# A change to a kernel

A Trainium2 kernel in Tile for eight cores. Each change is traced through the code before it is run; then its result is given, and at the end why.

## The inputs

From the reference program:

~~~python
D_MODEL = 1024
BATCH = 1
SEQ = 1024
DEPTH = 1
HEAD_DIM = 64
DSA_HEADS = 8
DIFF_HEADS = 4
DIFF_DIM = 64
IDX_HEADS = 8
IDX_DIM = 64
TOPK_MAX = 256
D_FF = 4 * D_MODEL
ROPE_THETA = 10000.0
EPS = 1e-6
Q_BLOCK = 128
NEG = -1e30
DSA_W = DSA_HEADS * HEAD_DIM
DIFF_W = DIFF_HEADS * 2 * DIFF_DIM
MIX_W = DSA_W + DIFF_W
IN_SIZES = (DSA_W, DSA_W, DSA_W,
            IDX_HEADS * IDX_DIM, IDX_DIM, IDX_HEADS,
            DIFF_W, DIFF_W, DIFF_W)
IN_COLS = int(sum(IN_SIZES))
SPLIT_POINTS = tuple(int(v) for v in np.cumsum(IN_SIZES)[:-1])
kernel_name = "hybrid_dsa_diffattn_sandwich_block"
f32 = jnp.float32
_drawn_inputs = setup_float32
def setup_float32(seed: int = 0) -> dict:
    key = jax.random.key(0)
    ks = jax.random.split(key, 16)
    nrm = jax.random.normal
    x = nrm(ks[0], (BATCH, SEQ, D_MODEL), f32)
    w_in = nrm(ks[1], (DEPTH, D_MODEL, IN_COLS), f32) * D_MODEL ** -0.5
    w_out = nrm(ks[2], (DEPTH, MIX_W, D_MODEL), f32) * MIX_W ** -0.5
    w_up = nrm(ks[3], (DEPTH, D_MODEL, D_FF), f32) * D_MODEL ** -0.5
    w_down = nrm(ks[4], (DEPTH, D_FF, D_MODEL), f32) * D_FF ** -0.5
    g_pre_mix = 1.0 + 0.02 * nrm(ks[5], (DEPTH, D_MODEL), f32)
    g_post_mix = 1.0 + 0.02 * nrm(ks[6], (DEPTH, D_MODEL), f32)
    g_pre_mlp = 1.0 + 0.02 * nrm(ks[7], (DEPTH, D_MODEL), f32)
    g_post_mlp = 1.0 + 0.02 * nrm(ks[8], (DEPTH, D_MODEL), f32)
    g_diff_sub = 1.0 + 0.02 * nrm(ks[9], (DEPTH, 2 * DIFF_DIM), f32)
    lambda_q1 = 0.1 * nrm(ks[10], (DEPTH, DIFF_DIM), f32)
    lambda_k1 = 0.1 * nrm(ks[11], (DEPTH, DIFF_DIM), f32)
    lambda_q2 = 0.1 * nrm(ks[12], (DEPTH, DIFF_DIM), f32)
    lambda_k2 = 0.1 * nrm(ks[13], (DEPTH, DIFF_DIM), f32)
    return {"x": x, "w_in": w_in, "w_out": w_out, "w_up": w_up, "w_down": w_down,
            "g_pre_mix": g_pre_mix, "g_post_mix": g_post_mix,
            "g_pre_mlp": g_pre_mlp, "g_post_mlp": g_post_mlp,
            "g_diff_sub": g_diff_sub,
            "lambda_q1": lambda_q1, "lambda_k1": lambda_k1,
            "lambda_q2": lambda_q2, "lambda_k2": lambda_k2}
def setup_float32(seed=0):
    import zlib
    import numpy as np
    out = dict(_drawn_inputs(seed))
    spreads = {}
    factors = {'g_post_mix': 3.651,
     'g_pre_mlp': 13.243,
     'g_post_mlp': 19.133,
     'g_diff_sub': 3.414,
     'lambda_q1': 8.0,
     'lambda_q2': 2.841}
    for name, (base, spread) in spreads.items():
        noise = np.random.default_rng([zlib.crc32(name.encode()), seed]).standard_normal(out[name].shape)
        drawn = base * np.exp(spread * noise) if base else spread * noise
        out[name] = __import__('jax').numpy.asarray(drawn.astype(out[name].dtype))
    for name, factor in factors.items():
        out[name] = (out[name] * factor).astype(out[name].dtype)
    return out
def setup_inputs():
    return {k: jnp.asarray(v).astype(jnp.bfloat16) for k, v in setup_float32(0).items()}
~~~

## The kernel

This version passes the check below.

~~~python
import math
import ml_dtypes
import numpy as np
import concourse.bass as bass
import concourse.tile as tile
from concourse import mybir
from concourse.replica_groups import get_cc_xor_peer_info
BF = mybir.dt.bfloat16
F32 = mybir.dt.float32
F16 = mybir.dt.float16
ALU = mybir.AluOpType
ACTF = mybir.ActivationFunctionType
AX = mybir.AxisListType
S = 1024
D = 1024
OQA, OKA, OVA, OQI, OKI, OWI, OQD, OKD, OVD = 0, 512, 1024, 1536, 2048, 2112, 2120, 2632, 3144
TOPK = 256
NROUND = 13
SAFE = (60.0 * 8.0) ** 2
EPS = 1e-6
BIGM = 1e30
BIGC = 30000.0
NNEAR, NFAR = 4, 4
GROUPS = [list(range(8))]
def input_shard_spec():
    return {}
def _consts():
    bf = ml_dtypes.bfloat16
    inv = 1.0 / (10000.0 ** (np.arange(0, 64, 2, dtype=np.float32) / 64))
    ang = np.arange(S, dtype=np.float32)[:, None] * inv[None, :]
    cos, sin = np.cos(ang), np.sin(ang)
    cs = np.stack([np.tile(cos, (1, 4)), np.tile(sin, (1, 4))], 1)
    csn = np.concatenate([cos, cos, -sin, sin], 1)
    rot = np.zeros((128, 128), np.float32)
    for b in range(2):
        for d in range(32):
            rot[64 * b + d, 64 * b + d + 32] = -1.0
            rot[64 * b + d + 32, 64 * b + d] = 1.0
    pos = np.arange(128)[None, :] * 8 + np.arange(8)[:, None]
    caus = np.where(np.arange(S)[None, None, :] <= pos[:, :, None], 0.0, -BIGC)
    cs_k = cs.reshape(8, 128, 2, 128).transpose(1, 0, 2, 3)
    cs_o = csn.reshape(128, 8, 128).transpose(1, 0, 2)
    idn = np.stack([np.eye(128), rot.T], 1)
    c = {"csk": cs_k, "cso": cs_o, "caus": caus, "idn": idn}
    return {k: np.ascontiguousarray(v).astype(bf) for k, v in c.items()}
def kernel(tc: tile.TileContext, ins: dict, outs: list) -> None:
    nc = tc.nc
    out = outs[0]
    C = {k: nc.inline_tensor(v, name=k + "_const") for k, v in _consts().items()}
    pid = nc.partition_id()
    x = ins["x"][0]
    w_in = ins["w_in"][0].rearrange("(k p) c -> p k c", p=128)
    w_out = ins["w_out"][0].rearrange("(k p) c -> p k c", p=128)
    w_up = ins["w_up"][0].rearrange("(k p) c -> p k c", p=128)
    w_down = ins["w_down"][0].rearrange("(k p) c -> p k c", p=128)
    ld = nc.sync.dma_start
    lda = nc.scalar.dma_start
    ldp = nc.gpsimd.dma_start
    V, A, P, G = nc.vector, nc.scalar, nc.tensor, nc.gpsimd
    from contextlib import ExitStack
    es = ExitStack()
    with es:
        cst = es.enter_context(tc.sbuf_pool(name="cst", bufs=1))
        big = es.enter_context(tc.sbuf_pool(name="big", bufs=1))
        ps = es.enter_context(tc.psum_pool(name="ps", bufs=1))
        KB = 1024
        def T(name, shape, dt, kb):
            return big.tile(shape, dt, name=name, offset=int(kb * KB))
        def psA(name, dt=F32, n=1024):
            return ps.tile([128, n], dt, name=name, tag="A", bufs=2)
        def after(inst, prev):
            tc.add_manual_dep(inst.ins, prev.ins.name, mybir.DependencyInfo(mybir.DependencyClass.NoSync, mybir.DependencyReason.DATA), reason="order")
        ring = [[0, 1, 2, 3], 0]
        def psB(name, dt=F32, n=512, slot=None):
            if slot is None:
                slot = ring[0][ring[1] % len(ring[0])]
                ring[1] += 1
            return ps.tile([128, n], dt, name=name, tag=f"B{slot}", bufs=1)
        PTs = T("PT", [128, 2, 8, 2, 4, 128], BF, 96)
        PT = [PTs[:, g] for g in range(2)]
        for g in range(2):
            for kb in range(1, 8):
                G.memset(PT[g][:, kb, :, :, 0 : 16 * kb], 0.0)
        idn = cst.tile([128, 2, 128], BF, name="idn")
        ld(out=idn[:], in_=C["idn"][:])
        ident, rotT = idn[:, 0, :], idn[:, 1, :]
        g2 = cst.tile([17, 128], BF, name="g2")
        lda(out=g2[0:8, :], in_=ins["g_pre_mix"][0].rearrange("(k p) -> k p", p=128))
        lda(out=g2[8:16, :], in_=ins["g_pre_mlp"][0].rearrange("(k p) -> k p", p=128))
        lda(out=g2[16:17, :], in_=ins["g_diff_sub"][0:1, :])
        xs = [T(f"x{t}", [128, D], BF, 2 * t) for t in range(8)]
        wki = T("wki", [128, 8, 72], BF, 40)
        for t in range(8):
            ld(out=xs[t][:], in_=x[128 * t : 128 * t + 128, :])
        ld(out=wki[:], in_=w_in[:, :, OKI : OKI + 72])
        xo = cst.tile([128, D], BF, name="xo")
        ld(out=xo[:], in_=x.rearrange("(i r) d -> i r d", r=8)[:, bass.ds(pid, 1), :])
        csk = [T(f"csk{hf}", [128, 4, 2, 128], BF, 64 + 2 * hf) for hf in range(2)]
        ld(out=csk[0][:], in_=C["csk"][:, 0:4])
        wqi = T("wqi", [128, 8, 512], BF, 32)
        ld(out=wqi[:], in_=w_in[:, :, OQI : OQI + 512])
        ld(out=csk[1][:], in_=C["csk"][:, 4:8])
        wkv = T("wkv", [128, 8, 256], BF, 42)
        for j, off in enumerate((OKA, OKD)):
            ld(out=wkv[:, :, 64 * j : 64 * j + 64], in_=w_in[:, :, bass.ds(pid * 64 + off, 64)])
        cson = cst.tile([128, 128], BF, name="cson")
        ld(out=cson[:], in_=C["cso"][bass.ds(pid, 1), :, :])
        for j, off in enumerate((OVA, OVD)):
            ld(out=wkv[:, :, 128 + 64 * j : 192 + 64 * j], in_=w_in[:, :, bass.ds(pid * 64 + off, 64)])
        caus = cst.tile([128, S], BF, name="caus")
        ld(out=caus[:], in_=C["caus"][bass.ds(pid, 1), :, :])
        cauz = cst.tile([128, S], BF, name="cauz")
        V.tensor_scalar(out=cauz[:], in0=caus[:], scalar1=0.5 * BIGC, scalar2=4.0, op0=ALU.add, op1=ALU.mult)
        wqs = []
        for a, off in enumerate((OQA, OQD)):
            w = T(f"wq{a}", [128, 8, 512], BF, 8 * a)
            ld(out=w[:], in_=w_in[:, :, off : off + 512])
            wqs.append(w)
        lmb = cst.tile([128, 4, 64], BF, name="lmb")
        for j, n in enumerate(("lambda_q1", "lambda_k1", "lambda_q2", "lambda_k2")):
            ld(out=lmb[:, j, :], in_=ins[n][0:1, :].to_broadcast([128, 64]))
        gpm = cst.tile([128, D], BF, name="gpm")
        gpl = cst.tile([128, D], BF, name="gpl")
        gpq = cst.tile([128, D], BF, name="gpq")
        for t, n in ((gpm, "g_post_mix"), (gpq, "g_pre_mlp"), (gpl, "g_post_mlp")):
            ld(out=t[:], in_=ins[n][0:1, :].to_broadcast([128, D]))
        ones = cst.tile([128, 128], BF, name="ones")
        V.memset(ones[:], 1.0)
        pad = cst.tile([128, 1], F32, name="pad")
        for _ in range(18):
            V.memset(pad[:], 0.0)
        mhalf = cst.tile([128, 8], F32, name="mhalf")
        V.memset(mhalf[:], -0.5)
        def rsqrt(dst, ms):
            G.tensor_tensor(out=dst, in0=ms, in1=mhalf[:, 0 : ms.shape[-1]], op=ALU.pow)
        def rsqrt_eps(dst, ms):
            V.tensor_scalar(out=ms, in0=ms, scalar1=EPS, scalar2=None, op0=ALU.add)
            rsqrt(dst, ms)
        jks = []
        def mean_sq(dst, src, n, w=None):
            w = w or src.shape[-1]
            jk = T(f"junk{len(jks)}", [128, w], BF, 82)
            jks.append(jk)
            return A.activation(out=jk[:], in_=src, func=ACTF.Square, scale=float(n) ** -0.5, accum_out=dst)
        pe_order = ExitStack()
        pe_order.enter_context(tc.manual_schedule(engines={mybir.EngineType.PE, mybir.EngineType.Pool}))
        def warm(n, slot=None):
            pw_ = psB("warm", slot=slot)
            for _ in range(n):
                P.matmul(pw_[:], lhsT=ones[:], rhs=xo[:, 0:512], start=True, stop=True)
        pw0 = psB("warm0")
        for _ in range(92):
            P.matmul(pw0[:, 0:64], lhsT=ones[:], rhs=ones[:, 0:64], start=True, stop=True)
        def warm_a(n):
            pw_ = psA("warma")
            for _ in range(n):
                P.matmul(pw_[:, 0:512], lhsT=ones[:], rhs=xo[:, 0:512], start=True, stop=True)
        pg = psB("pg", BF)
        P.transpose(out=pg[:, 0:17], in_=g2[:], identity=ident[0:17, 0:17])
        gT = cst.tile([128, 17], F32, name="gT")
        V.tensor_copy(out=gT[:], in_=pg[:, 0:17])
        ssk = cst.tile([128, 8], F32, name="ssk")
        rk = cst.tile([128, 8], F32, name="rk")
        hT = T("hT", [128, 8, S], BF, 16)
        csr = T("csr", [128, 2, S], BF, 84)
        def xt(hf, ks):
            for k in ks:
                pt = psA("pt", BF, 512) if k % 4 == 3 else psB("pt", BF)
                for j in range(4):
                    P.transpose(out=pt[:, 128 * j : 128 * j + 128], in_=xs[4 * hf + j][:, 128 * k : 128 * k + 128], identity=ident)
                dst = hT[:, k, 512 * hf : 512 * hf + 512]
                V.tensor_scalar(out=dst, in0=pt[:], scalar1=gT[:, k : k + 1], scalar2=None, op0=ALU.mult)
        sqs = []
        wkd = T("wkd", [128, 8, 2, 64], BF, 46)
        for hf in range(2):
            for j in range(4):
                sqs.append(mean_sq(ssk[:, 4 * hf + j : 4 * hf + j + 1], xs[4 * hf + j][:], D))
            rsqrt_eps(rk[:, 4 * hf : 4 * hf + 4], ssk[:, 4 * hf : 4 * hf + 4])
            if hf == 0:
                for kk in range(2):
                    G.tensor_copy(out=wkd[:, 4 * kk : 4 * kk + 4], in_=wki[:, 4 * kk : 4 * kk + 4, 0:64].unsqueeze(2).to_broadcast([128, 4, 2, 64]))
        csr_act = [None, None]
        def csr_half(hf):
            dr = T(f"dr{hf}", [128, 4, 128], BF, 92 + hf)
            for j in range(4):
                V.tensor_scalar(out=dr[:, j, :], in0=ident, scalar1=rk[:, 4 * hf + j : 4 * hf + j + 1], scalar2=None, op0=ALU.mult)
            pc = psA("pc")
            for a in range(2):
                for j in range(4):
                    P.matmul(pc[:, 512 * a + 128 * j : 512 * a + 128 * j + 128], lhsT=csk[hf][:, j, a, :], rhs=dr[:, j, :], start=True, stop=True)
            csr_act[hf] = A.activation(out=csr[:, :, 512 * hf : 512 * hf + 512], in_=pc[:].rearrange("p (a s) -> p a s", a=2), func=ACTF.Copy)
        rix = [0]
        raws = []
        def rope_t(dst, raw_ps, hf):
            i = rix[0] % 3
            rix[0] += 1
            raw = T(f"raw{rix[0]}", [128, 512], BF, 70.5 + 3 * i)
            t1 = T(f"rt1{rix[0]}", [128, 512], BF, 71.5 + 3 * i)
            t2 = T(f"rt2{rix[0]}", [128, 512], BF, 72.5 + 3 * i)
            sl = slice(512 * hf, 512 * hf + 512)
            raw_act = A.activation(out=raw[:], in_=raw_ps, func=ACTF.Copy)
            after(raw_act, sqs[7])
            raws.append(raw_act)
            def finish(slot=None, pool=False):
                rp = psA("rot")[:, 0:512] if pool else psB("rot", slot=slot)[:]
                P.matmul(rp, lhsT=rotT, rhs=raw[:], start=True, stop=True)
                if pool:
                    rs_ = T("rots", [128, 512], BF, 68)
                    A.activation(out=rs_[:], in_=rp, func=ACTF.Copy)
                    rp = rs_[:]
                E = G if pool else V
                E.tensor_tensor(out=t1[:], in0=raw[:], in1=csr[:, 0, sl], op=ALU.mult)
                E.tensor_tensor(out=t2[:], in0=rp, in1=csr[:, 1, sl], op=ALU.mult)
                E.tensor_tensor(out=dst, in0=t1[:], in1=t2[:], op=ALU.add)
            return finish
        class Gather:
            def __init__(self, *dsts):
                self.cm = tc.collective(replica_groups=GROUPS, shared_outs=[d[:] for d in dsts], sems=len(dsts))
                self.cc = self.cm.__enter__()
                self.left = len(dsts)
                self.pend = []
            def send(self, dst, src):
                sem = self.cc.sems[len(self.pend)]
                self.pend.append((dst, sem, self.cc.remote_dma_broadcast_einops(dst[:], src[:], remote_sem=sem, repeat="R p f -> S p R f")))
            def wait(self, i):
                dst, sem, inc = self.pend[i]
                self.cc.wait_inc(sem, inc, acquire=[dst[:]])
                self.left -= 1
                if not self.left:
                    self.cm.__exit__(None, None, None)
        VW = 522
        kvK = [T(f"kvK{h}", [128, 8, 512], BF, 128 + 8 * h) for h in range(2)]
        kvV = [T(f"kvV{h}", [128, 8, VW], BF, 144 + 8.25 * h) for h in range(2)]
        km = [T(f"km{h}", [128, 512], BF, 48 + h) for h in range(2)]
        vm = [T(f"vm{h}", [128, VW], BF, 50 + 1.25 * h) for h in range(2)]
        kiT = T("kiT", [128, S], BF, 80)
        def k_mm(pk, hf, ks):
            for k in ks:
                P.matmul(pk, lhsT=wkv[:, k, 0:128], rhs=hT[:, k, 512 * hf : 512 * hf + 512], start=(k == 0), stop=(k == 7))
        def ki_mm(pk, hf, k):
            P.matmul(pk, lhsT=wkd[:, k, :, :].rearrange("p a c -> p (a c)"), rhs=hT[:, k, 512 * hf : 512 * hf + 512], start=(k == 0), stop=(k == 7))
        vmv = [v[:, 0:520].rearrange("p (t a d) -> p t a d", t=4, a=2) for v in vm]
        def vproj(t):
            for k in range(8):
                P.matmul(pvs[t][:, 128 * (t % 4) : 128 * (t % 4) + 128], lhsT=hT[:, k, 128 * t : 128 * t + 128], rhs=wkv[:, k, 128:256], start=(k == 0), stop=(k == 7))
        def vstore(t):
            A.activation(out=vmv[t // 4][:, t % 4, :, 0:64], in_=pvs[t][:, 128 * (t % 4) : 128 * (t % 4) + 128].rearrange("p (a d) -> p a d", a=2), func=ACTF.Copy, scale=rk[:, t : t + 1])
        for h in range(2):
            G.memset(vm[h][:], 1.0)
        xt(0, range(8))
        xt(1, range(8))
        pki0 = psB("pki")[:]
        for k in range(8):
            ki_mm(pki0, 0, k)
        fi0 = rope_t(kiT[:, 0:512], pki0, 0)
        csr_half(0)
        hTo = cst.tile([128, 8, 128], BF, name="hTo")
        for kk in range(2):
            pt = psB("pto", BF)
            for j in range(4):
                c = 512 * kk + 128 * j
                P.transpose(out=pt[:, 128 * j : 128 * j + 128], in_=xo[:, c : c + 128], identity=ident)
            V.tensor_tensor(
                out=hTo[:, 4 * kk : 4 * kk + 4, :],
                in0=pt[:].rearrange("p (j s) -> p j s", j=4),
                in1=gT[:, 4 * kk : 4 * kk + 4].unsqueeze(2).to_broadcast([128, 4, 128]),
                op=ALU.mult,
            )
        pki1 = psB("pki")[:]
        for k in range(8):
            ki_mm(pki1, 1, k)
        fi0()
        csr_half(1)
        fi1 = rope_t(kiT[:, 512:1024], pki1, 1)
        pq = psB("pqi")
        for k in range(8):
            P.matmul(pq[:], lhsT=hTo[:, k, :], rhs=wqi[:, k, :], start=(k == 0), stop=(k == 7))
            if k == 3:
                fi1()
        pw = psB("pw")
        for k in range(8):
            P.matmul(pw[:, 0:8], lhsT=hTo[:, k, :], rhs=wki[:, k, 64:72], start=(k == 0), stop=(k == 7))
        sso = cst.tile([128, 1], F32, name="sso")
        after(mean_sq(sso[:], xo[:], D), csr_act[0])
        rso = cst.tile([128, 1], F32, name="rso")
        rsqrt_eps(rso[:], sso[:])
        dro = cst.tile([128, 128], BF, name="dro")
        G.tensor_scalar(out=dro[:], in0=ident, scalar1=rso[:], scalar2=None, op0=ALU.mult)
        def rope_n(dst, raw_ps, nm, kb, E=V):
            raw = T("rn" + nm, [128, 8, 64], BF, kb)
            t1 = T("rn1" + nm, [128, 8, 64], BF, kb + 1)
            t2 = T("rn2" + nm, [128, 8, 64], BF, kb + 2)
            A.activation(out=raw[:].rearrange("p h d -> p (h d)"), in_=raw_ps, func=ACTF.Copy, scale=rso[:])
            E.tensor_tensor(out=t1[:], in0=raw[:], in1=cson[:, 0:64].unsqueeze(1).to_broadcast([128, 8, 64]), op=ALU.mult)
            for b in range(2):
                E.tensor_tensor(
                    out=t2[:, :, 32 * b : 32 * b + 32],
                    in0=raw[:, :, 32 - 32 * b : 64 - 32 * b],
                    in1=cson[:, 64 + 32 * b : 96 + 32 * b].unsqueeze(1).to_broadcast([128, 8, 32]),
                    op=ALU.mult,
                )
            return E.tensor_tensor(out=dst, in0=t1[:], in1=t2[:], op=ALU.add)
        qin = T("qin", [128, 8, 64], BF, 55)
        rope_n(qin[:], pq[:], "i", 56)
        wix = cst.tile([128, 8], F32, name="wix")
        V.tensor_copy(out=wix[:], in_=pw[:, 0:8])
        pk0 = psA("pk")[:, 0:512]
        k_mm(pk0, 0, range(8))
        fk0 = rope_t(km[0][:], pk0, 0)
        qiT = cst.tile([128, 4, 128], BF, name="qiT")
        def qi_t():
            pt = psB("ptqi", BF, slot=2)
            for m in range(4):
                P.transpose(out=pt[:, 128 * m : 128 * m + 128], in_=qin[:, 2 * m : 2 * m + 2, :].rearrange("p h d -> p (h d)"), identity=ident)
            V.tensor_copy(out=qiT[:].rearrange("p a b -> p (a b)"), in_=pt[:])
        qi_t()
        pk1 = psB("pk", slot=3)[:]
        k_mm(pk1, 1, range(4))
        fk0(2)
        ksq = [T(f"ksq{h}", [128, 512], BF, 53 + h) for h in range(2)]
        dgw = cst.tile([128, 8, 128], BF, name="dgw")
        for h in range(8):
            if h < 4:
                after(A.activation(out=dgw[:, h, :], in_=ident, func=ACTF.Copy, scale=wix[:, h : h + 1]), raws[1])
            else:
                G.tensor_scalar(out=dgw[:, h, :], in0=ident, scalar1=wix[:, h : h + 1], scalar2=None, op0=ALU.mult)
        gat = Gather(*kvK, *kvV)
        gat.send(kvK[0], km[0])
        qn = T("qn", [128, 8, 2, 64], BF, 76.5)
        def qproj(a, pq2, mid=None):
            for k in range(8):
                P.matmul(pq2, lhsT=hTo[:, k, :], rhs=wqs[a][:, k, :], start=(k == 0), stop=(k == 7))
                if k == 3 and mid:
                    mid()
        def qrope(a, pq2, E=G):
            return rope_n(qn[:, :, a, :], pq2, f"q{a}", 73.5 - 3 * a, E)
        pvs = {}
        ring[0] = [0, 1]
        pscs = []
        rl_act = []
        units = [(m, n) for n in range(2) for m in range(4)]
        def logits(i):
            m, n = units[i]
            if i % 3 == 2:
                pl = [psB("pl", slot=b)[:] for b in range(2)]
            else:
                pa = psA("pl")
                pl = [pa[:, 0:512], pa[:, 512:1024]]
            rl = [T(f"rl{m}_{n}_{b}", [128, 512], BF, 88 + 2 * (i % 4) + b) for b in range(2)]
            for b in range(2):
                P.matmul(pl[b], lhsT=qiT[64 * b : 64 * b + 64, m, :], rhs=kiT[64 * b : 64 * b + 64, 512 * n : 512 * n + 512], start=True, stop=True)
            rl_act.append(A.activation(out=rl[0][:], in_=pl[0], func=ACTF.Relu))
            V.tensor_scalar(out=rl[1][:], in0=pl[1], scalar1=0.0, scalar2=None, op0=ALU.max)
            return rl
        def weigh(i, rl):
            m, n = units[i]
            if m == 0:
                pscs.append(psB("psc", slot=2 + n))
            for b in range(2):
                P.matmul(pscs[n][:], lhsT=dgw[:, 2 * m + b, :], rhs=rl[b][:], start=(m == 0 and b == 0), stop=(m == 3 and b == 1))
        sc = T("sc", [128, S], F16, 64)
        amx = cst.tile([128, 2], F32, name="amx")
        def peak(n):
            return V.tensor_reduce(out=amx[:, n : n + 1], in_=pscs[n][:], axis=AX.X, op=ALU.max, apply_absolute_value=True)
        def scored(n, inv):
            return V.scalar_tensor_tensor(out=sc[:, 512 * n : 512 * n + 512], in0=pscs[n][:], scalar=inv[:], in1=cauz[:, 512 * n : 512 * n + 512], op0=ALU.mult, op1=ALU.min)
        lpr = cst.tile([128, 2, 64], F32, name="lpr")
        G.tensor_tensor(out=lpr[:], in0=lmb[:, 0:4:2, :], in1=lmb[:, 1:4:2, :], op=ALU.mult)
        w = 32
        while w:
            G.tensor_tensor(out=lpr[:, :, 0:w], in0=lpr[:, :, 0:w], in1=lpr[:, :, w : 2 * w], op=ALU.add)
            w //= 2
        ods = []
        for g in range(2):
            od = cst.tile([128, 2, 129], F32, name=f"od{g}")
            G.memset(od[:, :, 128:129], math.sqrt(128 * EPS))
            ods.append(od)
        rls = [logits(0), logits(1)]
        for i in range(8):
            if i < 6:
                rls.append(logits(i + 2))
            if i < 4:
                k_mm(pk1, 1, (4 + i,))
            if i == 3:
                fk1 = rope_t(km[1][:], pk1, 1)
            weigh(i, rls[i])
            if i == 4:
                peak_i = peak(0)
        fk1(pool=True)
        gat.send(kvK[1], km[1])
        pq0 = psB("pq2", slot=1)[:]
        qproj(0, pq0)
        for h in range(2):
            after(A.activation(out=ksq[h][:], in_=km[h][:], func=ACTF.Square), rl_act[7])
        ring[0], ring[1] = [0, 1, 2, 3], 2
        for tt in range(0, 8, 2):
            pvs[tt] = pvs[tt + 1] = psB("pvb")
            for t in (tt, tt + 1):
                vproj(t)
            for t in (tt, tt + 1):
                vstore(t)
            if tt == 2:
                pn = psA("pn", n=8)
                for t in range(8):
                    P.matmul(pn[:, t : t + 1], lhsT=ksq[t // 4][:, 128 * (t % 4) : 128 * (t % 4) + 128], rhs=ones[:, 0:1], start=True, stop=True)
                V.tensor_reduce(out=vm[1][:, 520:521], in_=pn[:], axis=AX.X, op=ALU.max)
                pq1 = psA("pq2")[:, 0:512]
                qproj(1, pq1)
                gat.send(kvV[0], vm[0])
                qrope(0, pq0)
                q1_i = qrope(1, pq1, V)
        warm(2, 2)
        gat.send(kvV[1], vm[1])
        qT = cst.tile([128, 8, 128], BF, name="qT")
        for h in range(2):
            pt = psB("ptq", BF)
            for j in range(4):
                P.transpose(out=pt[:, 128 * j : 128 * j + 128], in_=qn[:, 4 * h + j, :, :].rearrange("p a d -> p (a d)"), identity=ident)
            A.activation(out=qT[:, 4 * h : 4 * h + 4, :].rearrange("p a b -> p (a b)"), in_=pt[:], func=ACTF.Copy)
        peak(1)
        amax = cst.tile([128, 1], F32, name="amax")
        V.tensor_scalar(out=amax[:], in0=amx[:, 1:2], scalar1=amx[:, 0:1], scalar2=1e-20, op0=ALU.max, op1=ALU.max)
        ibnd = cst.tile([128, 1], F32, name="ibnd")
        V.reciprocal(out=ibnd[:], in_=amax[:])
        scored(0, ibnd)
        sc_inst = scored(1, ibnd)
        step = [2.003 / 2.0 ** (i + 1) for i in range(NROUND)]
        th = cst.tile([128, 1], F32, name="th", bufs=3)
        V.memset(th[:], -1.0015 + step[0])
        dumpd = T("dumpd", [128, S], BF, 66)
        def sm(name):
            return cst.tile([128, 1], F32, name=name, bufs=3)
        for i in range(NROUND):
            cd, un, qs, tn = sm("cd"), sm("un"), sm("qs"), sm("th")
            cnt = V.tensor_scalar(out=dumpd[:], in0=sc[:], scalar1=th[:], scalar2=None, op0=ALU.is_ge, op1=ALU.add, accum_out=cd[:])
            if i == 4:
                after(cnt, q1_i)
            V.tensor_scalar(out=un[:], in0=th[:], scalar1=step[min(i + 1, NROUND - 1)], scalar2=None, op0=ALU.subtract)
            V.tensor_scalar(out=qs[:], in0=cd[:], scalar1=TOPK - 0.5, scalar2=step[i], op0=ALU.is_ge, op1=ALU.mult)
            V.tensor_tensor(out=tn[:], in0=qs[:], in1=un[:], op=ALU.add)
            th = tn
        lo, hi = th, sm("hi")
        V.tensor_scalar(out=hi[:], in0=lo[:], scalar1=step[-1], scalar2=None, op0=ALU.add)
        lam_init = 0.8 - 0.6 * math.exp(0.0)
        lex = cst.tile([128, 2], F32, name="lex")
        A.activation(out=lex[:], in_=lpr[:, :, 0], func=ACTF.Exp)
        lam = cst.tile([128, 1], F32, name="lam")
        V.scalar_tensor_tensor(out=lam[:], in0=lex[:, 0:1], scalar=lam_init, in1=lex[:, 1:2], op0=ALU.add, op1=ALU.subtract)
        def later(inst):
            after(inst, sc_inst)
            return inst
        rob = cst.tile([128, 1], BF, name="rob")
        later(V.tensor_copy(out=rob[:], in_=rso[:]))
        rinv = cst.tile([128, 1], F32, name="rinv")
        V.reciprocal(out=rinv[:], in_=rob[:])
        gs8 = cst.tile([128, 1], F32, name="gs8")
        G.tensor_scalar(out=gs8[:], in0=gT[:, 16:17], scalar1=1.0 - lam_init, scalar2=None, op0=ALU.mult)
        qsq = T("qsq", [128, 16, 64], BF, 82)
        qn3 = qn[:].rearrange("p r a d -> p (r a) d")
        G.tensor_tensor(out=qsq[:], in0=qn3, in1=qn3, op=ALU.mult)
        qss = T("qss", [128, 16, 32], F32, 94)
        G.tensor_tensor(out=qss[:], in0=qsq[:, :, 0:32], in1=qsq[:, :, 32:64], op=ALU.add)
        w = 16
        while w:
            G.tensor_tensor(out=qss[:, :, 0:w], in0=qss[:, :, 0:w], in1=qss[:, :, w : 2 * w], op=ALU.add)
            w //= 2
        for i in range(4):
            gat.wait(i)
        gpmq = cst.tile([128, D], BF, name="gpmq")
        xog = cst.tile([128, D], BF, name="xog")
        mix = cst.tile([128, D], BF, name="mix")
        def diff_r(g, prev=None):
            ri = cst.tile([128, 2, 2], F32, name=f"ri{g}")
            ri_i = V.reciprocal(out=ri[:].rearrange("p h c -> p (h c)"), in_=oc[:, g].rearrange("p h (c z) -> p (h c) z", z=130)[:, :, 64])
            if prev:
                after(ri_i, prev)
            ri2 = cst.tile([128, 2], F32, name=f"ri2{g}")
            ri2_i = V.tensor_scalar(out=ri2[:], in0=ri[:, :, 1], scalar1=lam[:], scalar2=None, op0=ALU.mult)
            return ri, ri2, ri2_i
        def od_pool(g, ri, ri2, ri2_i):
            o = oc[:, g].rearrange("p h (c a d) -> p h c a d", c=2, a=2)
            dt = cst.tile([128, 2, 2, 2, 64], F32, name=f"dt{g}")
            for h in range(2):
                for c, sc_ in enumerate((ri[:, h, 0:1], ri2[:, h : h + 1])):
                    G.tensor_scalar(out=dt[:, c, h, :, :], in0=o[:, h, c, :, 0:64], scalar1=sc_, scalar2=None, op0=ALU.mult)
            G.tensor_tensor(out=ods[g][:, :, 0:128], in0=dt[:, 0].rearrange("p h a d -> p h (a d)"), in1=dt[:, 1].rearrange("p h a d -> p h (a d)"), op=ALU.subtract)
        def od_dve(g, ri, ri2, prev):
            o = oc[:, g].rearrange("p h (c a d) -> p h c a d", c=2, a=2)
            dt = cst.tile([128, 2, 2, 64], F32, name=f"dt{g}")
            for h in range(2):
                A.activation(out=dt[:, h, :, :], in_=o[:, h, 1, :, 0:64], func=ACTF.Copy, scale=ri2[:, h : h + 1])
            for h in range(2):
                i = V.scalar_tensor_tensor(out=ods[g][:, h, 0:128].rearrange("p (a d) -> p a d", a=2), in0=o[:, h, 0, :, 0:64], scalar=ri[:, h, 0:1], in1=dt[:, h, :, :], op0=ALU.mult, op1=ALU.subtract)
                after(i, prev)
            return i
        def diff_m(g, prev=None):
            ss = cst.tile([128, 2], F32, name=f"dss{g}")
            djk = cst.tile([128, 129], BF, name="djk")
            for h in range(2):
                i = A.activation(out=djk[:], in_=ods[g][:, h, :], func=ACTF.Square, scale=128.0**-0.5, accum_out=ss[:, h : h + 1])
                if prev:
                    after(i, prev)
            rs = cst.tile([128, 2], F32, name=f"drs{g}")
            rsqrt(rs[:], ss[:])
            for h in range(2):
                c = 512 + 256 * g + 128 * h
                A.activation(out=mix[:, c : c + 128], in_=ods[g][:, h, 0:128], func=ACTF.Copy, scale=rs[:, h : h + 1])
        def scores(g, kb):
            q0 = 16 * kb
            n = 128 - q0
            st = psA("st")
            sv = st[:].rearrange("p (a z) -> p a z", a=2)[:, :, 0 : 4 * n].rearrange("p a (j n) -> p a j n", j=4)
            for j in range(4):
                r = 4 * g + j
                for a in range(2):
                    P.matmul(sv[:, a, j, :], lhsT=kvK[kb // 4][64 * a : 64 * a + 64, r, 128 * (kb % 4) : 128 * (kb % 4) + 128], rhs=qT[64 * a : 64 * a + 64, r, q0:128], start=(a == 0 or j == 0), stop=(a == 0))
            P.matmul(sv[:, 1, :, 0:16], lhsT=caus[:, 128 * kb : 128 * kb + 128], rhs=ident[:, q0 : q0 + 16].unsqueeze(1).to_broadcast([128, 4, 16]), start=False, stop=True)
            return A.activation(out=PT[g][:, kb, :, :, q0:128], in_=sv, func=ACTF.Exp, scale=0.125)
        def pv_diff(g, kb, accs):
            for j in range(4):
                h0 = 4 * g + 2 * (j // 2)
                o0 = 130 * (j % 2)
                P.matmul(
                    accs[j // 2][:, o0 : o0 + 130].rearrange("p (a d) -> p a d", a=2),
                    lhsT=PT[g][:, kb, 1, j, :],
                    rhs=kvV[kb // 4][:, h0 : h0 + 2, 130 * (kb % 4) + 65 : 130 * (kb % 4) + 130],
                    start=(kb == 0 and j % 2 == 0),
                    stop=(kb == 7 and j % 2 == 1),
                )
        cs = sm("cs")
        gt = T("gt", [128, S], BF, 10)
        gt_i = V.tensor_scalar(out=gt[:], in0=sc[:], scalar1=hi[:], scalar2=None, op0=ALU.is_ge, op1=ALU.add, accum_out=cs[:])
        ge = T("ge", [128, S], BF, 8)
        ge_i = V.tensor_scalar(out=ge[:], in0=sc[:], scalar1=lo[:], scalar2=None, op0=ALU.is_ge)
        after(ge_i, gt_i)
        room = sm("room")
        V.tensor_scalar(out=room[:], in0=cs[:], scalar1=-1.0, scalar2=TOPK + 0.5, op0=ALU.mult, op1=ALU.add)
        accs0 = [psB("accd", slot=b) for b in range(2)]
        for kb in range(8):
            scores(0, kb)
            if kb < 2:
                warm(1, 3)
            else:
                pv_diff(0, kb - 2, accs0)
        cum = T("cum", [128, S], F16, 12)
        se = T("se", [128, S], BF, 2)
        selT = T("selT", [128, 8, 128], BF, 92)
        se_i = []
        def ties(n, prev):
            sl = slice(512 * n, 512 * n + 512)
            i = V.tensor_tensor_scan(out=cum[:, sl], data0=ge[:, sl], data1=gt[:, sl], initial=0.0 if n == 0 else cum[:, 511:512], op0=ALU.add, op1=ALU.subtract)
            after(i, prev)
            se_i.append(V.scalar_tensor_tensor(out=se[:, sl], in0=cum[:, sl], scalar=room[:], in1=ge[:, sl], op0=ALU.is_le, op1=ALU.mult))
        def sel_t(n, prev):
            ptm = psA("ptm", n=512)
            for i, m in enumerate((gt, se)):
                for j in range(4):
                    c = 512 * n + 128 * j
                    P.matmul(ptm[:, 128 * j : 128 * j + 128], lhsT=m[:, c : c + 128], rhs=ident, start=(i == 0 and j == 0), stop=(i == 1 and j == 3))
            selt_act = A.activation(out=selT[:, 4 * n : 4 * n + 4, :], in_=ptm[:].rearrange("p (j s) -> p j s", j=4), func=ACTF.Sign)
            after(selt_act, prev)
            return selt_act
        oc = cst.tile([128, 2, 2, 260], F32, name="oc")
        def evac(g, accs, prev):
            for h in range(2):
                i = A.activation(out=oc[:, g, h, :], in_=accs[h][:, 0:260], func=ACTF.Copy)
                after(i, prev)
            return i
        accs1 = [psB("accd", slot=2 + b) for b in range(2)]
        for kb in range(8):
            act = scores(1, kb)
            if kb < 2:
                pv_diff(0, kb + 6, accs0)
            else:
                pv_diff(1, kb - 2, accs1)
            if kb == 1:
                evac(0, accs0, act)
                qk = cst.tile([128, 2], BF, name="qk")
                after(V.tensor_reduce(out=qk[:, 0:1], in_=qss[:, :, 0], axis=AX.X, op=ALU.max), ge_i)
                qk_i = V.tensor_reduce(out=qk[:, 1:2], in_=kvV[1][:, :, 520], axis=AX.X, op=ALU.max)
                after(qk_i, ge_i)
                ties(0, qk_i)
                rs0 = diff_r(0, se_i[0])
                od_pool(0, *rs0)
                ties(1, rs0[2])
            if kb == 5:
                pqm = psB("pqm", BF, slot=0)
                for a in range(2):
                    P.transpose(out=pqm[0:1, 128 * a : 128 * a + 128], in_=qk[:, a : a + 1], identity=ident)
                qk2 = cst.tile([1, 2], F32, name="qk2")
                after(V.tensor_reduce(out=qk2[:], in_=pqm[0:1, 0:256].rearrange("p (a c) -> p a c", a=2), axis=AX.X, op=ALU.max), se_i[1])
                flag = cst.tile([1, 1], mybir.dt.int32, name="flag")
                flag_i = V.tensor_scalar(out=flag[:], in0=qk2[:, 0:1], scalar1=qk2[:, 1:2], scalar2=SAFE, op0=ALU.mult, op1=ALU.is_le)
        sel_t(0, act)
        for kb in (6, 7):
            pv_diff(1, kb, accs1)
        ev_i = evac(1, accs1, act)
        selt_i = sel_t(1, ev_i)
        warm_a(3)
        def masks(g, prev=None):
            for kb in range(8):
                q0 = 16 * kb
                pa = PT[g][:, kb, 0, :, q0:128]
                E = G if g == 1 and kb > 4 else V
                i = E.tensor_tensor(out=pa, in0=pa, in1=selT[:, kb, q0:128].unsqueeze(1).to_broadcast([128, 4, 128 - q0]), op=ALU.mult)
                if E is V:
                    last = i
                    if prev is not None:
                        after(i, prev)
            return last
        def dsa_norm(g, av, prev=None):
            ra = cst.tile([128, 4], F32, name=f"ra{g}")
            i = V.reciprocal(out=ra[:], in_=av[:, :, 64])
            if prev:
                after(i, prev)
            V.tensor_tensor(out=mix[:, 256 * g : 256 * g + 256].rearrange("p (j d) -> p j d", j=4), in0=av[:, :, 0:64], in1=ra[:].unsqueeze(2).to_broadcast([128, 4, 64]), op=ALU.mult)
        def pv_dsa(g):
            acc = psB("acca", slot=g)
            wa = psA("wa")
            for kb in range(8):
                for j in range(4):
                    r = 4 * g + j
                    P.matmul(acc[:, 65 * j : 65 * j + 65], lhsT=PT[g][:, kb, 0, j, :], rhs=kvV[kb // 4][:, r, 130 * (kb % 4) : 130 * (kb % 4) + 65], start=(kb == 0 and j == 0), stop=(kb == 7 and j == 3))
                if kb < 4:
                    P.matmul(wa[:, 0:256], lhsT=ones[:], rhs=xo[:, 0:256], start=True, stop=True)
            return acc[:, 0:260].rearrange("p (j d) -> p j d", j=4)
        diff_m(0, selt_i)
        rs1 = diff_r(1, flag_i)
        last = masks(0, rs1[2])
        last = masks(1, od_dve(1, rs1[0], rs1[1], last))
        diff_m(1)
        G.tensor_tensor(out=gpmq[:], in0=gpm[:], in1=gpq[:], op=ALU.mult)
        G.tensor_tensor(out=xog[:], in0=xo[:], in1=gpq[:], op=ALU.mult)
        acc0 = pv_dsa(0)
        acc1 = pv_dsa(1)
        warm_a(2)
        dsa_norm(0, acc0, last)
        dsa_norm(1, acc1, last)
        pe_order.close()
        wu, wd = [None] * 8, [None] * 16
        lds = []
        def load(t, src):
            i = ld(out=t[:], in_=src)
            if lds:
                after(i, lds[-1])
            lds.append(i)
        def load_up(*ks):
            for k in ks:
                wu[k] = T(f"wu{k}", [128, 8, 512], BF, 8 * k)
                load(wu[k], w_up[:, :, 512 * k : 512 * k + 512])
        def load_down(*js):
            for j in js:
                wd[j] = T(f"wd{j}", [128, 2, D], BF, 64 + 4 * j)
                load(wd[j], w_down[:, 2 * j : 2 * j + 2, :])
        load_up(4, 7)
        load_down(5, 6, 4)
        load_up(6)
        wo1 = T("wo1", [128, 6, D], BF, 68)
        load(wo1, w_out[:, 2:8, :])
        wo0 = T("wo0", [128, 2, D], BF, 64)
        load(wo0, w_out[:, 0:2, :])
        load_up(5, 2, 3)
        fv = nc.values_load(flag[0:1, 0:1], min_val=0, max_val=1)
        with tc.If(fv < 1):
            mb = T("mb", [128, 2 * S], BF, 4)
            V.tensor_scalar(out=mb[:, S:], in0=caus[:], scalar1=BIGM / BIGC, scalar2=None, op0=ALU.mult)
            V.tensor_tensor(out=mb[:, 0:S], in0=se[:], in1=gt[:], op=ALU.max)
            V.tensor_scalar(out=mb[:, 0:S], in0=mb[:, 0:S], scalar1=-1.0, scalar2=BIGM, op0=ALU.add, op1=ALU.mult)
            V.tensor_tensor(out=mb[:, 0:S], in0=mb[:, 0:S], in1=mb[:, S:], op=ALU.min)
            qz = T("qz", [128, 2 * S], BF, 12)
            V.memset(qz[:], 0.0)
            for a in range(2):
                V.tensor_copy(out=qz[64 * a : 64 * a + 64, S * a : S * a + S], in_=qT[64 * a : 64 * a + 64, :, :].rearrange("p r q -> p (r q)"))
            dump2 = T("dump2", [128, S], BF, 8)
            dg = T("dg", [128, S], BF, 0)
            kf = [t[:].rearrange("p r s -> p (r s)") for t in kvK]
            pf = PTs[:].rearrange("p g k a j q -> p (g k a j q)")
            with tc.For_i(0, 2, 1) as a:
                with tc.For_i(0, 8, 1) as r:
                    sp = psA("sp")
                    for n in range(2):
                        P.matmul(sp[:, 512 * n : 512 * n + 512], lhsT=qz[:, bass.ds(a * S + r * 128, 128)], rhs=kf[n][:, bass.ds(r * 512, 512)], start=True, stop=True)
                    mx = cst.tile([128, 1], F32, name="mx")
                    V.tensor_tensor_reduce(out=dump2[:], in0=sp[:], in1=mb[:, bass.ds(a * S, S)], scale=1.0, scalar=-3.0e38, op0=ALU.add, op1=ALU.max, accum_out=mx[:])
                    V.tensor_scalar(out=dg[:, bass.ds(r * 128, 128)], in0=ident, scalar1=mx[:], scalar2=-1.0, op0=ALU.mult, op1=ALU.mult)
                with tc.For_i(0, 2, 1) as g:
                    for h in range(2):
                        with tc.For_i(0, 4, 1) as kb:
                            st = psB("st2", slot=1)
                            P.matmul(st[:], lhsT=ones[:], rhs=dg[:, bass.ds(g * 512, 512)], start=True, stop=False)
                            P.matmul(st[:].rearrange("p (j n) -> p j n", j=4), lhsT=mb[:, bass.ds(a * S + kb * 128 + 512 * h, 128)], rhs=ident.unsqueeze(1).to_broadcast([128, 4, 128]), start=False, stop=False)
                            for j in range(4):
                                P.matmul(
                                    st[:, 128 * j : 128 * j + 128],
                                    lhsT=kf[h][:, bass.ds(g * 2048 + kb * 128 + 512 * j, 128)],
                                    rhs=qz[:, bass.ds(a * S + g * 512 + 128 * j, 128)],
                                    start=False,
                                    stop=(j == 3),
                                )
                            A.activation(out=pf[:, bass.ds(kb * 2048 + a * 1024 + g * 512 + h * 8192, 512)], in_=st[:], func=ACTF.Exp, scale=0.125)
            of = oc[:].rearrange("p g h c -> p (g h c)")
            oa = cst.tile([128, 8, 65], F32, name="oa")
            oaf = oa[:].rearrange("p r d -> p (r d)")
            with tc.For_i(0, 4, 1) as m:
                with tc.For_i(0, 2, 1) as c:
                    po = psB("po", slot=0)
                    for a in range(2):
                        for kb in range(8):
                            n = 65 * (a + 1)
                            P.matmul(
                                po[:, 130 * a : 130 * a + n].rearrange("p (z d) -> p z d", d=65),
                                lhsT=pf[:, bass.ds(m * 256 + c * 128 + (2048 * kb + 1024 * a), 128)],
                                rhs=(kvV[kb // 4][:, bass.ds(m * 2, 2), 130 * (kb % 4) + 65 : 130 * (kb % 4) + 130] if a else kvV[kb // 4][:, bass.ds(m * 2 + c, 1), 130 * (kb % 4) : 130 * (kb % 4) + 65]),
                                start=(kb == 0),
                                stop=(kb == 7),
                            )
                    V.tensor_copy(out=oaf[:, bass.ds(m * 130 + c * 65, 65)], in_=po[:, 0:65])
                    V.tensor_copy(out=of[:, bass.ds(m * 260 + c * 130, 130)], in_=po[:, 130:260])
            for g in range(2):
                dsa_norm(g, oa[:, 4 * g : 4 * g + 4, :])
                od_pool(g, *diff_r(g))
                diff_m(g)
        pe_order.enter_context(tc.manual_schedule(engines={mybir.EngineType.PE}))
        load_up(0, 1)
        load_down(7, 8, 9, 10, 11, 12, 13, 14, 15, 0, 1, 2, 3)
        mixT = cst.tile([128, 8, 128], BF, name="mixT")
        ys = [psB("y", slot=n) for n in range(2)]
        yss = cst.tile([128, 2], F32, name="yss")
        def mix_t(kk):
            pt = psB("ptx", BF, slot=2 + kk)
            for j in range(4):
                c = 128 * (4 * kk + j)
                P.transpose(out=pt[:, 128 * j : 128 * j + 128], in_=mix[:, c : c + 128], identity=ident)
            src = pt[:].rearrange("p (j s) -> p j s", j=4)
            if kk:
                A.activation(out=mixT[:, 4:8, :], in_=src, func=ACTF.Copy, scale=gs8[:])
            else:
                V.tensor_copy(out=mixT[:, 0:4, :], in_=src)
        def y_part(kk, n):
            for i in range(4):
                k = 4 * kk + i
                P.matmul(ys[n][:], lhsT=mixT[:, k, :], rhs=(wo1[:, k - 2, 512 * n : 512 * n + 512] if k > 1 else wo0[:, k, 512 * n : 512 * n + 512]), start=(kk == 1 and i == 0), stop=(kk == 0 and i == 3))
        warm_a(1)
        mix_t(1)
        mix_t(0)
        for n in range(2):
            y_part(1, n)
        ptb = T("ptb", [128, D], BF, 128)
        for n in range(2):
            y_part(0, n)
            jk = T(f"yjk{n}", [128, 512], BF, 138 + n)
            A.activation(out=jk[:], in_=ys[n][:], func=ACTF.Square, scale=float(D) ** -0.5, accum_out=yss[:, n : n + 1])
        yms = cst.tile([128, 1], F32, name="yms")
        yms_i = V.tensor_scalar(out=yms[:], in0=yss[:, 0:1], scalar1=yss[:, 1:2], scalar2=EPS, op0=ALU.add, op1=ALU.add)
        for n in range(2):
            i = V.tensor_tensor(out=ptb[:, 512 * n : 512 * n + 512], in0=ys[n][:], in1=gpmq[:, 512 * n : 512 * n + 512], op=ALU.mult)
            if n:
                after(i, yms_i)
        pts = [psB("pta", slot=2 + kk) for kk in range(2)]
        for kk in range(2):
            for j in range(4):
                c = 512 * kk + 128 * j
                P.matmul(pts[kk][:, 128 * j : 128 * j + 128], lhsT=xog[:, c : c + 128], rhs=dro[:], start=(j == 0), stop=False)
        warm_a(4)
        yrs = cst.tile([128, 1], F32, name="yrs")
        rsqrt(yrs[:], yms[:])
        dry = cst.tile([128, 128], BF, name="dry")
        V.tensor_scalar(out=dry[:], in0=dro[:], scalar1=yrs[:], scalar2=None, op0=ALU.mult)
        x1 = T("x1", [128, D], F32, 130)
        u2 = T("u2", [128, 32, 128], BF, 144)
        fin = T("fin", [128, D], BF, 134)
        urs = [T(f"ur{j}", [128, 512], BF, 136 + j) for j in range(2)]
        a1T = cst.tile([128, 8, 128], BF, name="a1T")
        for kk in range(2):
            for j in range(4):
                c = 512 * kk + 128 * j
                P.matmul(pts[kk][:, 128 * j : 128 * j + 128], lhsT=ptb[:, c : c + 128], rhs=dry[:], start=False, stop=(j == 3))
            src = pts[kk][:].rearrange("p (j s) -> p j s", j=4)
            if kk == 0:
                a1_lastv = V.tensor_copy(out=a1T[:, 0:4, :], in_=src)
            else:
                A.activation(out=a1T[:, 4:8, :], in_=src, func=ACTF.Copy)
        ring[1] = 2
        for f4 in (4, 7, 6, 5, 2, 3, 0, 1):
            pu = psB("pu")
            for j in range(4):
                f = 4 * f4 + j
                for k in range(8):
                    P.matmul(pu[:, 128 * j : 128 * j + 128], lhsT=wu[f4][:, k, 128 * j : 128 * j + 128], rhs=a1T[:, k, :], start=(k == 0), stop=(k == 7))
            ur = urs[f4 % 2]
            A.activation(out=ur[:], in_=pu[:], func=ACTF.Relu)
            V.tensor_tensor(out=u2[:, 4 * f4 : 4 * f4 + 4, :].rearrange("p a b -> p (a b)"), in0=ur[:], in1=ur[:], op=ALU.mult)
        for n in range(2):
            sl = slice(512 * n, 512 * n + 512)
            after(V.scalar_tensor_tensor(out=x1[:, sl], in0=ys[n][:], scalar=yrs[:], in1=gpm[:, sl], op0=ALU.mult, op1=ALU.mult), a1_lastv)
        V.tensor_tensor(out=x1[:], in0=x1[:], in1=xo[:], op=ALU.add)
        ss1 = cst.tile([128, 1], F32, name="ss1")
        jk1 = T("jk1", [128, D], BF, 140)
        jk1_act = A.activation(out=jk1[:], in_=x1[:], func=ACTF.Square, scale=float(D) ** -0.5, accum_out=ss1[:])
        r1 = cst.tile([128, 1], F32, name="r1")
        rsqrt_eps(r1[:], ss1[:])
        rho = cst.tile([128, 1], F32, name="rho")
        V.tensor_tensor(out=rho[:], in0=r1[:], in1=rinv[:], op=ALU.mult)
        irho = cst.tile([128, 1], F32, name="irho")
        V.reciprocal(out=irho[:], in_=rho[:])
        irho2 = cst.tile([128, 1], F32, name="irho2")
        V.tensor_tensor(out=irho2[:], in0=irho[:], in1=irho[:], op=ALU.mult)
        zeps = cst.tile([128, 1], F32, name="zeps")
        V.scalar_tensor_tensor(out=zeps[:], in0=irho2[:], scalar=EPS, in1=irho2[:], op0=ALU.mult, op1=ALU.mult)
        zss = cst.tile([128, 3], F32, name="zss")
        zt = T("zt", [128, D], F32, 140)
        zms = cst.tile([128, 1], F32, name="zms")
        cols = [slice(0, 512), slice(512, 896), slice(896, 1024)]
        for n, sl in enumerate(cols):
            w = sl.stop - sl.start
            y2 = psA("y2", n=512)
            for i in range(32):
                f = (i + 8) % 32
                P.matmul(y2[:, 0:w], lhsT=u2[:, f, :], rhs=wd[f // 2][:, f % 2, sl], start=(i == 0), stop=(i == 31))
            jk = T(f"zjk{n}", [128, w], BF, 138)
            A.activation(out=jk[:], in_=y2[:, 0:w], func=ACTF.Square, scale=float(D) ** -0.5, accum_out=zss[:, n : n + 1])
            V.tensor_tensor(out=zt[:, sl], in0=y2[:, 0:w], in1=gpl[:, sl], op=ALU.mult)
            if n == 1:
                V.scalar_tensor_tensor(out=zms[:], in0=zss[:, 0:1], scalar=zss[:, 1:2], in1=zeps[:], op0=ALU.add, op1=ALU.add)
        zrs = cst.tile([128, 1], F32, name="zrs")
        G.tensor_tensor(out=zrs[:], in0=zss[:, 2:3], in1=zms[:], op=ALU.add)
        rsqrt(zrs[:], zrs[:])
        for n in range(4):
            sl = slice(256 * n, 256 * n + 256)
            V.scalar_tensor_tensor(out=fin[:, sl], in0=zt[:, sl], scalar=zrs[:], in1=x1[:, sl], op0=ALU.mult, op1=ALU.add)
        pe_order.close()
        every = T("every", [128, 8, D], BF, 0)
        rows = out[0].rearrange("(i r) d -> i r d", r=8)
        SP = mybir.EngineType.SP
        with tc.collective(replica_groups=GROUPS, shared_outs=[every[:]], sems=NNEAR + NFAR) as cc:
            for arm in tc.SwitchCoreId([mybir.EngineType.Pool, SP, mybir.EngineType.Activation]):
                rank = arm.logical % 8
                base = arm.logical - rank
                to = {k: get_cc_xor_peer_info(base + k, k, node_id_4=arm.node_id_4) for k in range(1, 8)}
                near = [k for k in to if to[k].peer_dma_mask == 0xFFFF]
                far = [k for k in to if k not in near]
                parts = [(near, n, D // NNEAR, cc.sems[n]) for n in range(NNEAR)]
                parts = [q for n in range(NFAR) for q in (parts[n], (far, n, D // NFAR, cc.sems[NNEAR + n]))]
                if rank:
                    for ks, n, w, sem in parts:
                        if rank in ks:
                            t = to[rank]
                            cc.remote_dma(every[:, rank, w * n : w * n + w], fin[:, w * n : w * n + w], remote_sem=sem, pid=t.peer_pid, routing_id=t.peer_routing_id, dma_engine_mask=t.peer_dma_mask)
                else:
                    cc.wait_entry_barrier(synchronizes=[every[:]])
                    for n in range(4):
                        A.dma_start(out=rows[:, 0, 256 * n : 256 * n + 256], in_=fin[:, 256 * n : 256 * n + 256])
                    for ks, n, w, sem in parts:
                        if ks:
                            lo, hi = min(ks), max(ks) + 1
                            assert ks == list(range(lo, hi))
                            c = slice(w * n, w * n + w)
                            cc.wait_inc(sem, sum(to[k].peer_dma_mask.bit_count() for k in ks), acquire=[every[:, lo:hi, c]])
                            ld(out=rows[:, lo:hi, c], in_=every[:, lo:hi, c])
~~~

## The check

Each version is built for the chip and then run in the instruction-level simulator with its race detector on. The run must end, and the outputs must be finite and agree with the reference within bounds. A version can fail by a data race, a semaphore race, a deadlock, NaN or inf, wrong values, a read of memory that it has not written, or a refusal by the build. The simulator fills memory that was never written with NaN and refuses most reads of bytes that still belong to an earlier tile. Tile gives a tile its slot at its first write; tiles of one tag take their slots in the order in which the code first writes them, while other ready work may be reordered; a deadlock over slots is found when the kernel is built. The race detector takes semaphore waits and drains, with what follows from them, as order. Queue order serves between TensorE's matmuls and transposes, except in the row-tile case below; on another engine it does not order a compute instruction's write after an earlier compute instruction's read, whatever the distance. It also counts as data races, when nothing orders them, two engines on one PSUM bank and 32-partition quadrant, reads included; two matmuls from different row tiles of one tiling mode into one bank and quadrant; and two Pool instructions in which different Q7 cores both read or both write the same 16 partitions, the cores being counted from each operand's start partition. A wait on an engine's compute instruction covers its earlier compute instructions. Most reads of SBUF or PSUM bytes last written under another tensor's name are refused, padding included.

## Change 1, to the kernel above

~~~diff
--- before.py
+++ after.py
@@ -379,13 +379,13 @@
         for i in range(8):
             if i < 6:
                 rls.append(logits(i + 2))
-            if i < 4:
+            if i < 2:
                 k_mm(pk1, 1, (4 + i,))
-            if i == 3:
-                fk1 = rope_t(km[1][:], pk1, 1)
             weigh(i, rls[i])
             if i == 4:
                 peak_i = peak(0)
+        k_mm(pk1, 1, (6, 7))
+        fk1 = rope_t(km[1][:], pk1, 1)
         fk1(pool=True)
         gat.send(kvK[1], km[1])
         pq0 = psB("pq2", slot=1)[:]
~~~

### Trace

1. The diff has one hunk, in the loop `for i in range(8)`, with three edits.
   - The guard `if i < 4:` on `k_mm(pk1, 1, (4 + i,))` becomes `if i < 2:`, so contraction steps k=6 and k=7 leave the loop.
   - `fk1 = rope_t(km[1][:], pk1, 1)` leaves trip i=3.
   - After the loop come `k_mm(pk1, 1, (6, 7))` and then `rope_t`.
   - Touched: PSUM tile `pk1` (tag B3), the `psc` tiles (tags B2 and B3), `hT`, `wkv`, and the raw/rt1/rt2 buffers of the fourth rope call. No shape and no semaphore count is edited.

2. Arithmetic of the accumulation. Before the loop, `k_mm(pk1, 1, range(4))` issues k=0..3, with `start=(k == 0)`. Trips i=0 and i=1 issue k=4 and k=5, and the tail issues k=6 and k=7 with `stop=(k == 7)`. All eight terms appear once, in order, into one [128, 512] fp32 output, which fills a whole 2 KiB bank. The sum itself is complete.

3. Operands and names. `wkv[:, k, 0:128]` and `hT[:, k, 512:1024]` were written long before, and the operands are the same legal ones for TensorE. `rope_t` still makes the fourth call, so `rix` before the increment is 3, `i` is 0 and raw sits at 70.5 KiB as before. `raws[1]`, used by the `dgw` copies, is still the second entry. `fk1` is assigned before `fk1(pool=True)`. Nothing is lost there.

4. Who owns tag B3 over time? `pk1 = psB("pk", slot=3)[:]` gives tag "B3" with `bufs=1`, so one tile holds it at a time. Its first write is the k=0 matmul before the loop. The next request for B3 is in `weigh`: `if m == 0: pscs.append(psB("psc", slot=2 + n))`. With `units = [(m, n) for n in range(2) for m in range(4)]`, units[0] is (0, 0) and takes B2, while units[4] is (0, 1) and takes B3. So trip i=4 asks for the bank that holds `pk1`.

5. Running the PE order by hand.
   - Before the loop: logits(0), logits(1).
   - i=0: logits(2), k=4, weigh(0), which opens psc in B2. The latest earlier B2 users, `ptqi` and the `rot` of `fk0(2)`, are read by instructions that do not depend on this loop.
   - i=1: logits(3), k=5, weigh(1).
   - i=2: logits(4), weigh(2). i=3: logits(5), weigh(3).
   - i=4: logits(6), weigh(4), whose first matmul writes the new `psc` in B3.
   - i=5: logits(7), weigh(5). i=6 and i=7: weigh(6), weigh(7).
   - Only then: k=6 and k=7 into `pk1`, and the raw copy that reads it.

6. When is `pk1` released? Its release depends on all its accessors: the matmuls up to k=7 and `raw_act = A.activation(out=raw[:], in_=raw_ps, ...)`. In the old order these stood at i=3, ahead of weigh(4), so B3 was free in time. Now the last three accessors come after weigh(4) in the code.

7. Could the scheduler hoist k=6 and k=7 above weigh(4)? At this point `pe_order.enter_context(tc.manual_schedule(engines={mybir.EngineType.PE, mybir.EngineType.Pool}))` is open, and it closes only after `dsa_norm(1, acc1, last)`. PE instructions keep the code's order. weigh(4) waits for B3; B3 waits for k=7 and its reader; k=7 stands behind weigh(4) on PE. That is a closed cycle. Another bank cannot serve, since the tag has a single buffer.

8. Could the two tiles simply share the bank and yield wrong sums or a conflict? Tile allocates slots and emits waits, so `psc` receives no address while `pk1` lives. The Trainium skill's PSUM page says that a second `first_mm` in a bank clears the first group's bits, but that situation is never reached.

9. Remaining places. `after(..., rl_act[7])` on the `ksq` squares has its entry from trip i=5 and adds no earlier constraint. `pq0` in B1 follows the `pl` of logits(5), which is read by then. The `rot` tile of `fk1(pool=True)` draws on tag A, whose `pl` readers do not wait on `pk1`. None of these adds an earlier fault.

10. Weighing. The only fault found is the cycle over B3, certain on every schedule because PE order is fixed and the tag has one slot. The forecast is a deadlock, reported while the kernel is built, at the first matmul of weigh(4).

Verdict before the run: it deadlocks (chance of passing: 3 in 100).

### Result

The version deadlocked.

~~~text
concourse.bass_interp.DeadlockException: Deadlock detected!
Tile psc_677 (needed by I-678, InstMatmult from kernel.py::360) is waiting for a slot of tag 'B3' of pool 'ps' (bufs=1); all of that tag's slots are held by pk_575.
Tile wd5_1434 (needed by I-1435, InstDMACopy from kernel.py::643) is waiting for a slot of tag 'offset=86016 bytes=4096 bufs=1 align_bytes=32' of pool 'big' (bufs=1); all of that tag's slots are held by csr_308.
If the tiles on a line above must be live at the same time, raise bufs= for their tag or give some of them another tag.
If tiles on the same bytes must be live at the same time, give one of them other bytes, for example with offset= or a larger ring window.
Core 0, ins I-679, InstMatmult from kernel.py::360 deadlocked waiting for instruction I-678, InstMatmult from kernel.py::360 to start in instruction I-679
Core 0, ins I-684, InstMatmult from kernel.py::351 deadlocked waiting for instruction I-679, InstMatmult from kernel.py::360 to start in instruction I-684
Core 0, ins I-685, InstMatmult from kernel.py::351 deadlocked waiting for instruction I-684, InstMatmult from kernel.py::351 to start in instruction I-685
Core 0, ins I-686, InstActivation from kernel.py::352 deadlocked waiting for instruction I-685, InstMatmult from kernel.py::351 to complete in instruction I-686
Core 0, ins I-686, InstActivation from kernel.py::352 deadlocked waiting for instruction I-684, InstMatmult from kernel.py::351 to complete in instruction I-686
Core 0, ins I-687, InstTensorScalarPtr from kernel.py::353 deadlocked waiting for instruction I-685, InstMatmult from kernel.py::351 to complete in instruction I-687
Core 0, ins I-687, InstTensorScalarPtr from kernel.py::353 deadlocked waiting for instruction I-686, InstActivation from kernel.py::352 to complete in instruction I-687
Core 0, ins I-688, InstMatmult from kernel.py::360 deadlocked waiting for instruction I-685, InstMatmult from kernel.py::351 to start in instruction I-688
[cut]
~~~

## Trying a fix

Steps 4 to 7 found it: psc_677 is weigh(4)'s score tile, pk_575 is pk1, and I-678 waits for B3; wd5 behind csr follows, because fk1 still reads csr. A repair must give pk1 a bank that stays free until the tail: B1, once logits uses tag A alone.

~~~diff
--- before.py
+++ after.py
@@ -315,5 +315,5 @@
             V.tensor_copy(out=qiT[:].rearrange("p a b -> p (a b)"), in_=pt[:])
         qi_t()
-        pk1 = psB("pk", slot=3)[:]
+        pk1 = psB("pk", slot=1)[:]
         k_mm(pk1, 1, range(4))
         fk0(2)
@@ -342,9 +342,6 @@
         def logits(i):
             m, n = units[i]
-            if i % 3 == 2:
-                pl = [psB("pl", slot=b)[:] for b in range(2)]
-            else:
-                pa = psA("pl")
-                pl = [pa[:, 0:512], pa[:, 512:1024]]
+            pa = psA("pl")
+            pl = [pa[:, 0:512], pa[:, 512:1024]]
             rl = [T(f"rl{m}_{n}_{b}", [128, 512], BF, 88 + 2 * (i % 4) + b) for b in range(2)]
             for b in range(2):
~~~

pk1 follows pw in B1, whose reader wix precedes it, and keeps that bank until the raw copy; pq0 takes B1 only afterwards. weigh(4) finds B3 free once pqi has been copied. All eight logits pairs rotate through tag A's two buffers, each released by its ReLU readers, which wait for no later matmul. The PSUM total is unchanged. The remaining risk is a hidden slot cycle or race from the new order, which looks small. Chance of passing: 90 in 100.

The patched version passed the check.

The run confirms that the slot cycle is gone and that no other fault shows in the checked order; it does not test the two hunks apart, and the patched version was not run on a chip. The patch cures the fault and keeps the whole change. The words "must give pk1 a bank" in the try are too strong: the cycle is broken as soon as `pk1` and the second `psc` tile no longer share a single-buffer tag, or the tail stands ahead of weigh(4) again. Moving `pk1` is the way that the patch takes. It gives up B0 and B1 as a third buffer for logits(2) and logits(5), so fewer `pl` tiles can be live at once.

## Why change 1 failed

The deciding rules come from the check's text and from the message: a tile gets its slot at its first write, and a tag with `bufs=1` serves one live tile. `tc.manual_schedule` over PE makes the code's order binding, so a matmul behind the waiting one cannot go first. Before the change, k=6 stood in trip 2, k=7 and the raw copy in trip 3, all ahead of the first write of weigh(4).

On a chip. The build stops while the instructions are being ordered, so no program exists and nothing reaches a chip.

The trace in hindsight. The forecast was right. Steps 4 to 7 decided it: the B3 request at i=4, the last `pk1` accesses moved behind it, and the PE order that forbids hoisting them.

Step 9 is false in "The `rot` tile of `fk1(pool=True)` draws on tag A, whose `pl` readers do not wait on `pk1`": logits(6) is written on PE ahead of weigh(4), but logits(7) comes after the blocked matmul, and the message shows its readers I-686 and I-687 stuck behind it. That chain is downstream of the same cycle, so no second fault follows, and the patched version passed with the tail still after the loop.

Step 6 is inexact in "In the old order these stood at i=3": only k=7 and the raw copy stood there, while k=6 stood at i=2. Both trips are ahead of weigh(4), so the conclusion holds.

To carry over. When the last write or read of a tile in a single-buffer tag is moved later under a fixed engine order, find the next tile of that tag and check that its first write does not stand, on that engine, ahead of the moved accesses or of anything they wait for.
